# A change to a kernel

A Trainium2 kernel in Tile for eight cores. Each change is traced through the code before it is run; then its result is given, and at the end why.

## The inputs

From the reference program:

~~~python
D_MODEL = 1024
BATCH = 1
SEQ = 1024
DEPTH = 1
N_HEADS_DIFF = 8
HEAD_DIM_DIFF = 64
V_DIM_DIFF = 2 * HEAD_DIM_DIFF
Q_BLOCK = 128
N_HEADS_GLA = 4
KEY_DIM_GLA = D_MODEL // 2 // N_HEADS_GLA
VAL_DIM_GLA = D_MODEL // N_HEADS_GLA
GLA_RANK = 16
GLA_TAU = 16.0
GLA_CHUNK = 64
N_GROUPS = 4
EXPERTS_PER_GROUP = 8
N_EXPERTS = N_GROUPS * EXPERTS_PER_GROUP
TOP_K_IN_GROUP = 2
D_EXPERT = D_MODEL // 2
MOE_BLOCK = 128
LN_EPS = 1e-5
DEEPNORM_ALPHA = (2.0 * DEPTH) ** 0.25
DEEPNORM_BETA = (8.0 * DEPTH) ** -0.25
W_QA = N_HEADS_DIFF * 2 * HEAD_DIM_DIFF
W_KA = N_HEADS_DIFF * 2 * HEAD_DIM_DIFF
W_VA = N_HEADS_DIFF * V_DIM_DIFF
W_QB = N_HEADS_GLA * KEY_DIM_GLA
W_KB = N_HEADS_GLA * KEY_DIM_GLA
W_VB = N_HEADS_GLA * VAL_DIM_GLA
W_GB = N_HEADS_GLA * VAL_DIM_GLA
W_AB = GLA_RANK
W_GATES = 2 * D_MODEL
IN_WIDTHS = (W_QA, W_KA, W_VA, W_QB, W_KB, W_VB, W_GB, W_AB, W_GATES)
D_IN = W_QA + W_KA + W_VA + W_QB + W_KB + W_VB + W_GB + W_AB + W_GATES
~~~

## The kernel

This version passes the check below. Parts that the changes do not touch are left out, as marked.

~~~python
from contextlib import ExitStack
from concourse import bass, mybir
from concourse.masks import make_identity
from concourse.kernels.custom_comms.mesh import (
    tile_mesh_allgather_device,
    tile_mesh_alltoall_device,
)
G8 = [list(range(8))]
W8 = ("core_a", "core_b", "hbm")
BF = mybir.dt.bfloat16
F16 = mybir.dt.float16
F32 = mybir.dt.float32
I32 = mybir.dt.int32
A = mybir.ActivationFunctionType
OP = mybir.AluOpType
AX = mybir.AxisListType
ET = mybir.EngineType
EPS = 1e-5
ALPHA = 2.0 ** 0.25
# ... lines 20 to 26 left out
def kernel(tc, ins, outs):
    nc = tc.nc
    V, S, P, T = nc.vector, nc.scalar, nc.gpsimd, nc.tensor
# ... lines 30 to 35 left out
    with es:
        dram = es.enter_context(tc.tile_pool(name="dram", bufs=1, space=bass.MemoryType.DRAM))
        cp = es.enter_context(tc.sbuf_pool(name="const", bufs=1))
        sp2 = es.enter_context(tc.sbuf_pool(name="small2", bufs=2))
        big = es.enter_context(tc.sbuf_pool(name="big", bufs=1))
        ps = es.enter_context(tc.psum_pool(name="ps", bufs=1))
        def B(off_kb, shape, dt, name):
            return big.tile(shape, dt, name=name, offset=int(off_kb * KB))
        def PS(bank, shape, dt, name):
            return ps.tile(shape, dt, name=name, offset=2 * KB * bank)
        mmc = [0]
        def mm(shape, dt=F32):
            mmc[0] ^= 1
            return PS(mmc[0], shape, dt, f"mm{mmc[0]}")
        x_sb = cp.tile([128, 1024], BF, name="x_sb")
# ... lines 51 to 66 left out
        ident = cp.tile([128, 128], BF, name="ident")
# ... lines 68 to 70 left out
        u_all = dram.tile([1024, 1024], BF, name="u_all")
        y_part = dram.tile([1024, 1024], BF, name="y_part")
# ... lines 73 to 78 left out
        V.tensor_copy(out=cf[:], in_=ccol[:])
        ce = cp.tile([128, 1], F32, name="ce")
        S.activation(ce[:], cf[:], A.Tanh, scale=0.5)
        V.tensor_scalar(out=ce[:], in0=ce[:], scalar1=0.5, scalar2=0.5, op0=OP.mult, op1=OP.add)
        cond = cp.tile([128, 1], BF, name="cond")
        V.tensor_tensor(out=cond[:], in0=cf[:], in1=ce[:], op=OP.mult)
        def ln_stats(src, tag):
# ... lines 86 to 88 left out
            mv = sp2.tile([128, 2], F32, name="lnmv")
            V.bn_aggr(out=mv[:], in_=st[:].rearrange("p a b -> p (a b)"))
            rs = sp2.tile([128, 1], F32, name="lnrs")
# ... lines 92 to 94 left out
        mv, rs = ln_stats(x_sb, "ln1")
        xh = B(126.5, [128, 1024], BF, "xh")
        V.tensor_scalar(out=xh[:], in0=x_sb[:], scalar1=mv[:, 0:1], scalar2=rs[:], op0=OP.subtract, op1=OP.mult)
# ... lines 98 to 107 left out
        V.tensor_copy(out=adap[:, 0:16], in_=ps_a[:, 0:16])
        adaR = B(181.75, [128, 8, 16], F32, "adaR")
        with tc.collective(replica_groups=G8, shared_outs=[adaR[:], u[:]], sems=2) as cc:
            s0, s1 = cc.sems
            cc.remote_dma_broadcast_einops(adaR[:], adap[:, 0:16], remote_sem=s0, repeat="R p f -> S p R f")
            cc.remote_dma_broadcast_einops(u[:].rearrange("p r k t -> p r (k t)"), xhT[:], remote_sem=s1, repeat="R p f -> S p R f")
# ... lines 114 to 117 left out
            cc.wait_inc(s0, 16, acquire=[adaR[:]])
            cc.wait_inc(s1, 16, acquire=[u[:]])
        for q in range(1, 3):
            nc.sync.dma_start(out=wada[:, 2048 * q:2048 * q + 2048], in_=ins["w_ada"][0, :, 2048 * q:2048 * q + 2048])
        for at, off in ((0, 2048), (128, 4096), (272, 5120)):
# ... lines 123 to 142 left out
        with tc.issue_after(sent.ins), tc.issue_after(xh_done.ins):
# ... lines 144 to 177 left out
            tri = cp.tile([128, 128], BF, name="tri")
# ... lines 179 to 183 left out
            ones = cp.tile([128, 128], BF, name="ones")
# ... lines 185 to 191 left out
        V.tensor_copy(out=badT[:], in_=ps_b[:])
        V.tensor_reduce(out=adaT[:, 0:16], in_=adaR[:].rearrange("p r j -> p j r"), axis=AX.X, op=OP.add)
        V.tensor_tensor(out=adaT[:, 0:16], in0=adaT[:, 0:16], in1=badT[:, 0:16], op=OP.add)
        V.tensor_scalar(out=sc1p[:], in0=adaT[:, 8:16], scalar1=1.0, scalar2=None, op0=OP.add)
        for hh in range(2):
# ... lines 197 to 202 left out
        wg = B(0, [128, 4, 8, 512], BF, "wg")
# ... lines 204 to 252 left out
        wu = B(80, [128, 4, 8, 512], BF, "wu")
        wd = B(112, [128, 4, 4, 1024], BF, "wd")
        P.tensor_scalar(out=ggr[:], in0=ggr[:], scalar1=0.5, scalar2=None, op0=OP.mult)
        live = {}
# ... lines 257 to 268 left out
        def half(hh):
            return slice(512 * hh, 512 * hh + 512)
        def mmt(bank, key, shape, dt=F32):
# ... lines 272 to 299 left out
        def _(b, sl):
            p_ = mmt(sl["mm"][0], ("tok", b), [128, 512])
            for k in range(8):
                T.matmul(p_[:, 0:400], lhsT=u[:, b, k, :], rhs=w_tok[:, k, :], start=(k == 0), stop=(k == 7))
        @family("tka")
        def _(b, sl):
            p_ = live["tok", b]
            S.copy(Vv[:, b, :], p_[:, 0:272])
            t = sp2.tile([128, 128], F32, name="tg")
            S.activation(t[:], p_[:, 272:400], A.Tanh, scale=0.5)
# ... lines 310 to 318 left out
        def _(sl):
            V.tensor_tensor(out=lprod[:, 0, :], in0=lamt[:, 0, :], in1=lamt[:, 1, :], op=OP.mult)
            V.tensor_tensor(out=lprod[:, 1, :], in0=lamt[:, 2, :], in1=lamt[:, 3, :], op=OP.mult)
            V.tensor_reduce(out=lsum[:], in_=lprod[:], axis=AX.X, op=OP.add)
        @task("sv2")
        def _(sl):
            S.activation(lsum[:], lsum[:], A.Exp)
        @task("sv3")
        def _(sl):
            V.tensor_tensor(out=nlam[:], in0=lsum[:, 1:2], in1=lsum[:, 0:1], op=OP.subtract)
# ... lines 329 to 333 left out
        def _(ic, sl):
            i, c = divmod(ic, 10)
            L = 128 * (i + 1)
            if c == 0:
                live["su", i] = sp2.tile([128, 2], F32, name="su")
            p_ = PS(2 + 2 * c, [128, 512 if i < 4 else 1024], F32, f"S{c}")
            nh = (L + 511) // 512
            for hh in range(nh):
                e = min(L, 512 * hh + 512)
                last = hh == nh - 1
                T.matmul(p_[:, 512 * hh:e], lhsT=qA[c][:, 128 * i:128 * i + 128], rhs=kA[c][:, 512 * hh:e], start=True, stop=not last)
                if last:
                    T.matmul(p_[:, L - 128:L], lhsT=ident[:], rhs=cmask[:], start=False, stop=True)
            live["S", ic] = p_
        @family("M")
        def _(ic, sl):
            L = 128 * (ic // 10 + 1)
            nm = sp2.tile([128, 1], F32, name=f"nm{ic % 10}")
            V.tensor_reduce(out=nm[:], in_=live["S", ic][:, 0:L], axis=AX.X, op=OP.max, negate=True)
            live["nm", ic] = nm
        @family("E")
        def _(ic, sl):
# ... lines 356 to 361 left out
            S.activation(pt[:, 0:L], live.pop(("S", ic))[:, 0:L], A.Exp, bias=live.pop(("nm", ic))[:], accum_out=live["su", i][:, c:c + 1])
            live["P", ic] = pt
        @family("BL")
        def _(i, sl):
            L = 128 * (i + 1)
            su = live["su", i]
            r = sp2.tile([128, 2], F32, name="r")
            V.reciprocal(out=r[:], in_=su[:])
            cn = sp2.tile([128, 1], F32, name="cn")
# ... lines 371 to 373 left out
            V.scalar_tensor_tensor(out=at[:, 0:L], in0=live.pop(("P", 10 * i + 1))[:, 0:L], scalar=cn[:], in1=live.pop(("P", 10 * i))[:, 0:L], op0=OP.mult, op1=OP.add)
            live["at", i], live["r", i] = at, r
        @family("LM")
        def _(i, sl):
            lim = sp2.tile([128, 2], F32, name="lim")
            P.tensor_tensor(out=lim[:], in0=big2[:], in1=live.pop(("su", i))[:, 0:1].to_broadcast([128, 2]), op=OP.mult)
            r2 = sp2.tile([128, 1], F32, name="r2")
# ... lines 381 to 383 left out
        def _(i, sl):
            pt_ = PS(6, [128, 1024], BF, "tp")
            at = live.pop(("at", i))
            for j in range(i + 1):
                T.transpose(pt_[:, 128 * j:128 * j + 128], at[:, 128 * j:128 * j + 128], ident[:])
            live["tp", i] = pt_
        @family("C")
        def _(i, sl):
# ... lines 392 to 394 left out
            S.copy(aT[:, 0:L], live.pop(("tp", i))[:, 0:L])
            live["aT", i] = aT
        @family("PV")
        def _(i, sl):
            po = PS(7, [128, 128], F32, "po")
            aT = live.pop(("aT", i))
            for j in range(i + 1):
                T.matmul(po[:], lhsT=aT[:, 128 * j:128 * j + 128], rhs=Vv[:, j, 0:128], start=(j == 0), stop=(j == i))
            live["po", i] = po
        @family("OC")
        def _(i, sl):
            lim = live.pop(("lim", i))
            oc = sp2.tile([128, 128], F32, name="oc")
# ... lines 408 to 410 left out
        def _(i, sl):
            jk = sp2.tile([128, 128], F32, name="jk")
            sq = sp2.tile([128, 4], F32, name="sq")
            S.activation(jk[:], live["oc", i][:], A.Square, scale=live["r2", i][:], accum_out=sq[:, 0:1])
            live["sq", i] = sq
        @family("PW")
        def _(i, sl):
# ... lines 418 to 420 left out
            P.tensor_scalar(out=sq[:, 2:3], in0=sq[:, 0:1], scalar1=3.4028235e38 * 2.0 ** -20, scalar2=live.pop(("r2", i))[:], op0=OP.is_lt, op1=OP.mult)
# ... lines 422 to 427 left out
        def _(sl):
            p_ = mmt(sl["mm"][0], "dt", [16, 1024], BF)
            for b in range(8):
                T.transpose(p_[:, 128 * b:128 * b + 128], Vv[:, b, 256:272], ident[:])
        @task("da")
        def _(sl):
            live["abT"] = B(174.75, [16, 1024], BF, "abT")
            S.copy(live["abT"][:], live.pop("dt")[:])
        @family("dl")
        def _(hh, sl):
            q_ = mmt(sl["mm"][0], ("dl", hh), [128, 512])
            T.matmul(q_[:], lhsT=walp[:], rhs=live["abT"][:, half(hh)], start=True, stop=True)
        @family("db")
        def _(hh, sl):
            S.activation(az[:, half(hh)], live["dl", hh][:], A.Abs, bias=balf[:])
        @family("dz")
        def _(hh, sl):
            S.activation(z[:, half(hh)], live.pop(("dl", hh))[:], A.Identity, bias=balf[:])
        @task("dlog")
        def _(sl):
            S.activation(az[:], az[:], A.Exp, scale=-1.0)
            S.activation(az[:], az[:], A.Ln, bias=1.0)
        @task("ds1")
        def _(sl):
            V.scalar_tensor_tensor(out=z[:], in0=z[:], scalar=0.0, in1=az[:], op0=OP.min, op1=OP.subtract)
        @task("ds2")
        def _(sl):
            V.tensor_tensor_scan(out=Gc[:].rearrange("p c t -> p (c t)"), data0=rst[:], data1=z[:], initial=0.0, op0=OP.mult, op1=OP.add)
        @task("ds3")
        def _(sl):
            V.tensor_tensor(out=D[:], in0=Gc[:], in1=Gc[:, :, 31:32].to_broadcast([128, 16, 64]), op=OP.subtract)
# ... lines 459 to 462 left out
        def _(sl):
            S.activation(az[:], D[:].rearrange("p c t -> p (c t)"), A.Exp, scale=-1.0 / 16)
        @task("de2")
        def _(sl):
            S.activation(Ac[:], Gc[:, :, 63], A.Exp, scale=1.0 / 16)
            S.activation(Bc[:], D[:, :, 63], A.Exp, scale=1.0 / 16)
            S.activation(Cc[:], Gc[:, :, 31], A.Exp, scale=1.0 / 16)
        @task("de3")
        def _(sl):
            S.activation(z[:], D[:].rearrange("p c t -> p (c t)"), A.Exp, scale=1.0 / 16)
        for j, (nm_, w_) in enumerate((("ga", w_ga), ("gb", w_gb))):
            fams[nm_] = lambda hh, sl, w_=w_, nm_=nm_: chunk(w_, nm_, hh, sl)
            fams[nm_ + "e"] = lambda hh, sl, j=j, nm_=nm_: S.activation(gT[:, 4 * hh:4 * hh + 4, j, :], live.pop((nm_, hh))[:].rearrange("p (b t) -> p b t", t=128), A.Tanh, scale=0.5, bias=bgn[:, j:j + 1])
# ... lines 476 to 478 left out
        def _(hh, sl):
            V.tensor_tensor(out=kd[:, half(hh)], in0=live.pop(("kb", hh))[:], in1=az[:, half(hh)], op=OP.mult)
        @family("qbe")
        def _(hh, sl):
            V.scalar_tensor_tensor(out=qd[:, half(hh)], in0=live.pop(("qb", hh))[:], scalar=128.0 ** -0.5, in1=z[:, half(hh)], op0=OP.mult, op1=OP.mult)
        @family("gf")
        def _(q, sl):
            p_ = mmt(sl["mm"][0], ("gf", q), [128, 512], BF)
            for jj in range(4):
                b = 4 * q + jj
                T.transpose(p_[:, 128 * jj:128 * jj + 128], kd[:, 128 * b:128 * b + 128], ident[:])
        @family("gc")
        def _(q, sl):
# ... lines 492 to 496 left out
            S.copy(live["kt"][:, half(q)], live.pop(("gf", q))[:])
        @family("gk")
        def _(q, sl):
            kt = live["kt"]
            for hh in range(2):
                p_ = mmt(sl["mm"][hh], ("gk", q, hh), [128, 4, 128])
                for jj in range(4):
                    b = 4 * q + jj
                    T.matmul(p_[:, jj, :], lhsT=kt[64 * hh:64 * hh + 64, 128 * b:128 * b + 128], rhs=Vv[64 * hh:64 * hh + 64, b, 128:256], start=True, stop=True)
        @family("gv")
        def _(q, sl):
            kvv = live["kvb"][:].rearrange("p (b two) v -> p two b v", two=2)
            Bcv = Bc[:].rearrange("p (b two) -> p two b", two=2)
            for hh in range(2):
                V.tensor_tensor(out=kvv[:, hh, 4 * q:4 * q + 4, :], in0=live.pop(("gk", q, hh))[:], in1=Bcv[:, hh, 4 * q:4 * q + 4].rearrange("p (c o) -> p c o", o=1).to_broadcast([128, 4, 128]), op=OP.mult)
# ... lines 512 to 520 left out
        def _(q, sl):
            lo, hi = ((0, 7), (7, 15))[q]
            n = hi - lo
            e = V if q else P
            e.tensor_tensor(out=live["cs"][:, lo:hi, :], in0=live["St"][:, lo:hi, :], in1=Cc[:, lo + 1:hi + 1].rearrange("p (c o) -> p c o", o=1).to_broadcast([128, n, 128]), op=OP.mult)
        @family("gi")
        def _(q, sl):
            p_ = mmt(sl["mm"][0], ("gi", q), [128, 4, 128])
            for jj in range(4):
                s_ = slice(128 * (4 * q + jj), 128 * (4 * q + jj) + 128)
                T.matmul(p_[:, jj, :], lhsT=kd[:, s_], rhs=qd[:, s_], start=True, stop=True)
        @family("gm")
        def _(q, sl):
            if "am" not in live:
                live["am"] = B(180.75, [128, 8, 128], BF, "am")
            V.tensor_tensor(out=live["am"][:, 4 * q:4 * q + 4, :], in0=live.pop(("gi", q))[:], in1=gmask[:].rearrange("p (o t) -> p o t", o=1).to_broadcast([128, 4, 128]), op=OP.mult)
        @family("go")
        def _(q, sl):
            cs = live["cs"]
            p_ = mmt(sl["mm"][0], ("go", q), [128, 4, 128])
            for jj in range(4):
                b = 4 * q + jj
                T.matmul(p_[:, jj, :], lhsT=live["am"][:, b, :], rhs=Vv[:, b, 128:256], start=True, stop=False, skip_group_check=True)
                for hh in range(2):
                    cix = 2 * b + hh
                    if cix > 0:
                        T.matmul(p_[64 * hh:64 * hh + 64, jj, :], lhsT=qd[:, 64 * cix:64 * cix + 64], rhs=cs[:, cix - 1, :], start=False, stop=True, skip_group_check=True)
        @family("gq")
        def _(q, sl):
            for jj in range(4):
                jk = sp2.tile([128, 128], F32, name="jk")
                S.activation(jk[:], live["go", q][:, jj, :], A.Square, accum_out=sssq[:, 4 * q + jj:4 * q + jj + 1])
# ... lines 553 to 556 left out
        def _(sl):
            sv_ = sssq[:].rearrange("p (b o) -> p b o", o=1)
            V.tensor_copy(out=SNDb[:, :, 128:129], in_=sv_)
            return V.tensor_tensor(out=SNDb[:, :, 129:130], in0=sv_, in1=SNDb[:, :, 128:129], op=OP.subtract)
# ... lines 561 to 571 left out
"""
        def ada_take():
            V.tensor_reduce(out=adaT[:, 16:48], in_=adaR2[:].rearrange("p r j -> p j r"), axis=AX.X, op=OP.add)
# ... lines 575 to 578 left out
            V.tensor_tensor(out=alo[:], in0=adaT[:, 16:48], in1=ahi[:], op=OP.subtract)
        res_slots = {"m": "mm", "P": "P", "a": "at", "A": "aT"}
        with tc.collective(replica_groups=G8, shared_outs=[gts[:], adaR2[:], RCV[:], RCVb[:]], sems=4) as cc:
            sg_, s2, s0, s1 = cc.sems
            @task("gts")
            def _(sl):
                cc.remote_dma_broadcast_einops(gts[:], gT[:].rearrange("p b j t -> p b (j t)"), remote_sem=sg_, rearrange="R P S F -> S P R F")
                cc.remote_dma_broadcast_einops(adaR2[:], adap[:, 16:48], remote_sem=s2, repeat="R p f -> S p R f")
            with tc.manual_schedule(engines={ET.PE, ET.Activation, ET.DVE}):
                ps_a2 = PS(7, [128, 48], F32, "po")
                for j in range(16, 48):
                    T.matmul(ps_a2[:, j:j + 1], lhsT=wada[:, 128 * j:128 * j + 128], rhs=cond[:], start=True, stop=True)
# ... lines 591 to 604 left out
            cc.remote_dma_broadcast_einops(RCV[:], SND[:], remote_sem=s0, rearrange="R P S F -> S P R F")
            cc.remote_dma_broadcast_einops(RCVb[:], SNDb[:], remote_sem=s1, rearrange="R P S F -> S P R F")
            for t in (wu, wd):
                for g in range(4):
                    tc.keep_in_program_order(P.memset(t[0:1, g, 0, 0:1], 0.0))
            cc.wait_inc(s2, 16, acquire=[adaR2[:]])
            cc.wait_inc(sg_, 16, acquire=[gts[:]])
            cc.wait_inc(s0, 16, acquire=[RCV[:]])
            cc.wait_inc(s1, 16, acquire=[RCVb[:]])
        rows = {}
        for j, nm in enumerate(["ln1_g", "ln1_b", "ln2_g", "ln2_b"]):
            t = B(144 + 2 * j, [128, 1024], BF, "row_" + nm)
            nc.sync.dma_start(out=t[:], in_=ins[nm][0].partition_broadcast(128))
            rows[nm] = t
        load_expert(wu, "w_up_e", 8)
        load_expert(wd, "w_down_e", 4)
        arow = [B(152 + 4 * q, [128, 1024], F32, f"arow{q}") for q in range(4)]
        g1row, sh2row, sc2row, g2row = arow
        def spread(q, banks):
            for half_, bank in enumerate(banks):
                p_ = PS(bank, [128, 512], F32, f"sp{bank}")
                for jj in range(4):
                    k = 8 * q + 4 * half_ + jj
                    T.matmul(p_[:, 128 * jj:128 * jj + 128], lhsT=ahi[:, k:k + 1].to_broadcast([128, 128]), rhs=ident[:], start=True, stop=False)
                    T.matmul(p_[:, 128 * jj:128 * jj + 128], lhsT=alo[:, k:k + 1].to_broadcast([128, 128]), rhs=ident[:], start=False, stop=True)
                S.copy(arow[q][:, half(half_)], p_[:])
# ... lines 631 to 640 left out
        lo_, hi_ = slice(0, cut), slice(cut, 1024)
        def branch(q, j, w, src):
            p_ = PS(2 + 2 * q + j, [128, 4, 128], F32, f"br{q}{j}")
            for jj in range(4):
                n = 4 * q + jj
                for k in range(8):
                    T.matmul(p_[:, jj, :], lhsT=w[:, k, 128 * n:128 * n + 128], rhs=src[:, k, :], start=(k == 0), stop=(k == 7))
            pab[q, j] = p_
        def stats(src, done):
            st = sp2.tile([128, 2, 6], F32, name="lnst")
            for hh in range(2):
                done(hh)
                V.bn_stats(out=st[:, hh, :], in_=src[:, half(hh)])
            mv = sp2.tile([128, 2], F32, name="lnmv")
            V.bn_aggr(out=mv[:], in_=st[:].rearrange("p a b -> p (a b)"))
            rs = sp2.tile([128, 2], F32, name="lnrs2")
            P.tensor_scalar(out=rs[:, 0:1], in0=mv[:, 1:2], scalar1=EPS, scalar2=None, op0=OP.add)
            P.tensor_tensor(out=rs[:, 0:1], in0=rs[:, 0:1], in1=neghalf[:, 0:1], op=OP.pow)
            P.tensor_scalar(out=rs[:, 1:2], in0=mv[:, 0:1], scalar1=rs[:, 0:1], scalar2=-1.0, op0=OP.mult, op1=OP.mult)
            return mv, rs
        def norm_affine(out, src, mv, rs, grow, brow, tmp):
            S.activation(tmp[:, hi_], src[:, hi_], A.Identity, scale=rs[:, 0:1], bias=rs[:, 1:2])
            P.tensor_tensor(out=tmp[:, hi_], in0=tmp[:, hi_], in1=grow[:, hi_], op=OP.mult)
            P.tensor_tensor(out=out[:, hi_], in0=tmp[:, hi_], in1=brow[:, hi_], op=OP.add)
            for c_ in (half(0), slice(512, cut)):
                V.scalar_tensor_tensor(out=tmp[:, c_], in0=src[:, c_], scalar=mv[:, 0:1], in1=grow[:, c_], op0=OP.subtract, op1=OP.mult)
                V.scalar_tensor_tensor(out=out[:, c_], in0=tmp[:, c_], scalar=rs[:, 0:1], in1=brow[:, c_], op0=OP.mult, op1=OP.add)
        with tc.manual_schedule(engines={ET.PE, ET.Activation, ET.DVE}):
            ada_take()
            spread(0, (0, 1))
            for hf in range(2):
                p_ = PS(6 + hf, [128, 512], BF, f"oat{hf}")
                for jj in range(4):
                    T.transpose(p_[:, 128 * jj:128 * jj + 128], RCV[:, 4 * hf + jj, 0:128], ident[:])
                o_ = oaT[:, 4 * hf:4 * hf + 4, :].rearrange("p k t -> p (k t)")
                if hf == 0:
                    S.copy(o_, p_[:])
# ... lines 678 to 682 left out
            V.tensor_reduce(out=rs4[:], in_=ssq8[:].rearrange("p (h two) -> p h two", two=2), axis=AX.X, op=OP.add)
            P.tensor_scalar(out=rs4[:], in0=rs4[:], scalar1=1.0 / 256, scalar2=EPS, op0=OP.mult, op1=OP.add)
            P.tensor_tensor(out=rs4[:], in0=rs4[:], in1=neghalf[:], op=OP.pow)
            for h in range(4):
                V.tensor_scalar(out=diag[:, h, :], in0=ident[:], scalar1=rs4[:, h:h + 1], scalar2=None, op0=OP.mult)
            for hf in range(2):
                p_ = PS(6 + hf, [128, 512], F32, f"obt{hf}")
                for jj in range(4):
                    k = 4 * hf + jj
                    T.matmul(p_[:, 128 * jj:128 * jj + 128], lhsT=RCVb[:, k, 0:128], rhs=diag[:, k // 2, :], start=True, stop=True)
                o_ = obT[:, 4 * hf:4 * hf + 4, :].rearrange("p k t -> p (k t)")
                if hf == 0:
                    S.copy(o_, p_[:])
                else:
                    V.tensor_copy(out=o_, in_=p_[:])
            for q in range(2):
                V.scalar_tensor_tensor(out=ta[q][:], in0=gts[:, 4 * q:4 * q + 4, 0:128], scalar=1.0, in1=pab[q, 0][:], op0=OP.add, op1=OP.mult)
            spread(1, (0, 1))
            branch(0, 1, wbb, obT)
            branch(1, 1, wbb, obT)
            for q in range(2):
                V.scalar_tensor_tensor(out=tb[q][:], in0=gts[:, 4 * q:4 * q + 4, 128:256], scalar=1.0, in1=pab[q, 1][:], op0=OP.add, op1=OP.mult)
                V.tensor_tensor(out=mixT[:, 4 * q:4 * q + 4, :], in0=ta[q][:], in1=tb[q][:], op=OP.add)
            spread(2, (6, 7))
            py = [PS(hh, [128, 512], F32, f"mm{hh}") for hh in range(2)]
            for kk, hh in ((0, 0), (0, 1), (4, 0), (4, 1)):
                for k in range(kk, kk + 4):
                    T.matmul(py[hh][:], lhsT=mixT[:, k, :], rhs=wo[:, k, half(hh)], start=(k == 0), stop=(k == 7))
            spread(3, (4, 5))
            h1 = B(178, [128, 1024], F32, "h1")
            def h1_half(hh):
                V.tensor_tensor(out=h1[:, half(hh)], in0=py[hh][:], in1=g1row[:, half(hh)], op=OP.mult)
                V.scalar_tensor_tensor(out=h1[:, half(hh)], in0=x_sb[:, half(hh)], scalar=ALPHA, in1=h1[:, half(hh)], op0=OP.mult, op1=OP.add)
            mv, rs = stats(h1, h1_half)
            x1 = B(168, [128, 1024], F32, "x1")
            norm_affine(x1, h1, mv, rs, rows["ln1_g"], rows["ln1_b"], h1)
            mv, rs = stats(x1, lambda hh: None)
            u2 = B(174, [128, 1024], BF, "u2")
            norm_affine(u2, x1, mv, rs, sc2row, sh2row, h1)
        Wt = cp.tile([128, 8, 4], F32, name="Wt")
        Wt2 = cp.tile([128, 8, 4], F32, name="Wt2")
        Wd = cp.tile([128, 8, 4], F32, name="Wd")
        lg = cp.tile([128, 36], F32, name="lg")
        ngm = cp.tile([128, 1], F32, name="ngm")
        eg = cp.tile([128, 4], F32, name="eg")
        gw = cp.tile([128, 1], F32, name="gw")
        pen = cp.tile([128, 4], F32, name="pen")
        elm = cp.tile([128, 4, 8], F32, name="elm")
        m8 = cp.tile([128, 8], F32, name="m8")
        w12 = cp.tile([128, 4], F32, name="w12")
        u2T = B(172, [128, 8, 128], BF, "u2T")
        with tc.collective(replica_groups=G8, shared_outs=[u_all[:, :], Wd[:]], sems=3) as cc:
            s0, s1, s2 = cc.sems
            n0 = cc.remote_dma_broadcast_einops(u_all[:, 0:512], u2[:, 0:512], remote_sem=s0, repeat="R p f -> S (R p) f")
            with tc.manual_schedule(engines={ET.PE, ET.Activation, ET.DVE}):
                for hf in range(2):
                    p_ = PS(6 + hf, [128, 512], BF, f"u2t{hf}")
                    for jj in range(4):
                        k = 4 * hf + jj
                        T.transpose(p_[:, 128 * jj:128 * jj + 128], u2[:, 128 * k:128 * k + 128], ident[:])
                    o_ = u2T[:, 4 * hf:4 * hf + 4, :].rearrange("p k t -> p (k t)")
                    if hf == 0:
                        S.copy(o_, p_[:])
                    else:
                        V.tensor_copy(out=o_, in_=p_[:])
                pl = PS(2, [128, 36], F32, "pl")
                for k in range(8):
                    T.matmul(pl[:], lhsT=u2T[:, k, :], rhs=wrt[:, k, :], start=(k == 0), stop=(k == 7))
                V.tensor_tensor(out=lg[:], in0=pl[:], in1=brt[:], op=OP.add)
                V.tensor_reduce(out=ngm[:], in_=lg[:, 0:4], axis=AX.X, op=OP.max, negate=True)
                S.activation(eg[:], lg[:, 0:4], A.Exp, bias=ngm[:], accum_out=gw[:])
                V.tensor_scalar(out=pen[:], in0=lg[:, 0:4], scalar1=ngm[:], scalar2=0.0, op0=OP.add, op1=OP.is_equal)
                V.tensor_scalar(out=pen[:], in0=pen[:], scalar1=-1.0, scalar2=1e30, op0=OP.add, op1=OP.mult)
                V.tensor_tensor(out=elm[:], in0=lg[:, 4:36].rearrange("p (g j) -> p g j", g=4), in1=pen[:].rearrange("p (g o) -> p g o", o=1).to_broadcast([128, 4, 8]), op=OP.add)
                V.max(out=m8[:], in_=elm[:].rearrange("p g j -> p (g j)"))
                V.tensor_tensor(out=w12[:, 2:3], in0=m8[:, 1:2], in1=m8[:, 0:1], op=OP.subtract)
                S.activation(w12[:, 2:3], w12[:, 2:3], A.Exp)
                V.scalar_tensor_tensor(out=w12[:, 0:1], in0=w12[:, 2:3], scalar=1.0, in1=gw[:], op0=OP.add, op1=OP.mult)
                V.reciprocal(out=w12[:, 0:1], in_=w12[:, 0:1])
                V.tensor_tensor(out=w12[:, 1:2], in0=w12[:, 0:1], in1=w12[:, 2:3], op=OP.mult)
                elv = elm[:].rearrange("p g j -> p j g")
                V.tensor_scalar(out=Wt[:], in0=elv, scalar1=m8[:, 0:1], scalar2=w12[:, 0:1], op0=OP.is_equal, op1=OP.mult)
                V.tensor_scalar(out=Wt2[:], in0=elv, scalar1=m8[:, 1:2], scalar2=w12[:, 1:2], op0=OP.is_equal, op1=OP.mult)
                wt_done = V.tensor_tensor(out=Wt[:], in0=Wt[:], in1=Wt2[:], op=OP.add)
            cc.remote_dma_broadcast_einops(Wd[:], Wt[:], remote_sem=s1, rearrange="R P S F -> S P R F")
            n2 = cc.remote_dma_broadcast_einops(u_all[:, 512:1024], u2[:, 512:1024], remote_sem=s2, repeat="R p f -> S (R p) f")
# ... lines 769 to 951 stand in the diff
~~~

## The check

Each version is built for the chip and then run in the instruction-level simulator with its race detector on. The run must end, and the outputs must be finite and agree with the reference within bounds. A version can fail by a data race, a semaphore race, a deadlock, NaN or inf, wrong values, a read of memory that it has not written, or a refusal by the build. The simulator fills memory that was never written with NaN and refuses most reads of bytes that still belong to an earlier tile. Tile gives a tile its slot at its first write; tiles of one tag take their slots in the order in which the code first writes them, while other ready work may be reordered; a deadlock over slots is found when the kernel is built. The race detector takes semaphore waits and drains, with what follows from them, as order. Queue order serves between TensorE's matmuls and transposes, except in the row-tile case below; on another engine it does not order a compute instruction's write after an earlier compute instruction's read, whatever the distance. It also counts as data races, when nothing orders them, two engines on one PSUM bank and 32-partition quadrant, reads included; two matmuls from different row tiles of one tiling mode into one bank and quadrant; and two Pool instructions in which different Q7 cores both read or both write the same 16 partitions, the cores being counted from each operand's start partition. A wait on an engine's compute instruction covers its earlier compute instructions. Most reads of SBUF or PSUM bytes last written under another tensor's name are refused, padding included.

## Change 1, to the kernel above

~~~diff
--- before.py
+++ after.py
@@ -769,183 +769,200 @@
             cc.wait_inc(s1, 16, acquire=[Wd[:]])
             cc.wait_inc(s0, n0, acquire=[u_all[:, 0:512]])
             cc.wait_inc(s2, n2, acquire=[u_all[:, 512:1024]])
+        N_PASS = 4
         ifr = cp.tile([128, 128], BF, name="ifr")
         P.iota(ifr[:], pattern=[[1, 128]], base=0, channel_multiplier=0, allow_small_or_imprecise_dtypes=True)
-        if32 = cp.tile([128, 32], F32, name="if32")
-        P.iota(if32[:], pattern=[[1, 32]], base=0, channel_multiplier=0, allow_small_or_imprecise_dtypes=True)
-        gb8 = cp.tile([128, 4], F32, name="gb8")
-        P.iota(gb8[:], pattern=[[1024, 4]], base=0, channel_multiplier=0, allow_small_or_imprecise_dtypes=True)
-        jb = cp.tile([1, 4, 8], F32, name="jb")
-        P.iota(jb[:], pattern=[[0, 4], [128, 8]], base=0, channel_multiplier=0, allow_small_or_imprecise_dtypes=True)
+        ift = cp.tile([128, N_PASS, 4, 2], F32, name="ift")
+        P.iota(ift[:], pattern=[[256, N_PASS], [1024, 4], [128, 2]], base=0, channel_multiplier=0, allow_small_or_imprecise_dtypes=True)
+        gb8 = cp.tile([1, 8, 4], BF, name="gb8")
+        P.iota(gb8[:], pattern=[[0, 8], [1024, 4]], base=0, channel_multiplier=0, allow_small_or_imprecise_dtypes=True)
+        jb = cp.tile([1, N_PASS, 4, 2], F32, name="jb")
+        P.iota(jb[:], pattern=[[256, N_PASS], [0, 4], [128, 2]], base=0, channel_multiplier=0, allow_small_or_imprecise_dtypes=True)
         vals = cp.tile([128, 8, 4], BF, name="vals")
         P.iota(vals[:, :, 0:1], pattern=[[0, 8], [0, 1]], base=0, channel_multiplier=1, allow_small_or_imprecise_dtypes=True)
-        P.iota(vals[:, :, 1:2], pattern=[[1, 8], [0, 1]], base=1, channel_multiplier=0, allow_small_or_imprecise_dtypes=True)
-        one32 = cp.tile([128, 4, 8], F32, name="one32")
-        V.memset(one32[:], 1.0)
-        V.memset(one32[:, :, 0:1], 0.0)
+        P.iota(vals[:, :, 1:2], pattern=[[128, 8], [0, 1]], base=2048, channel_multiplier=0, allow_small_or_imprecise_dtypes=True)
         xg = [B(32 + 2 * j, [128, 1024], BF, f"xg{j}") for j in range(8)]
-        xTg = [B(48 + 8 * j, [128, 8, 512], BF, f"xTg{j}") for j in range(2)]
-        hT = B(64, [128, 4, 512], BF, "hT")
-        sgt = [B(68 + j, [128, 512], BF, f"sgt{j}") for j in range(2)]
-        yr = [B(70 + 2 * j, [128, 1024], BF, f"yr{j}") for j in range(4)]
+        xTg = [B(48 + 4 * j, [128, 8, 256], BF, f"xTg{j}") for j in range(2)]
+        hT = [B(56 + 2 * j, [128, 4, 256], BF, f"hT{j}") for j in range(2)]
+        sgt = [B(60 + j, [128, 2, 256], BF, f"sgt{j}") for j in range(2)]
+        yr = [B(62 + 2 * j, [128, 1024], BF, f"yr{j}") for j in range(8)]
         for t in xg:
             P.memset(t[:], 0.0)
-        with tc.issue_after(wt_done.ins):
-            for t in sgt:
-                V.memset(t[:], 0.0)
-            V.memset(hT[:], 0.0)
+        pgu = [PS(j, [128, 2, 256], F32, f"pgu{j}") for j in range(4)]
         M = cp.tile([128, 8, 4], BF, name="M")
-        V.tensor_scalar(out=M[:], in0=Wd[:], scalar1=0.0, scalar2=None, op0=OP.is_gt)
         wtk = cp.tile([128, 8, 1], F32, name="wtk")
-        V.tensor_reduce(out=wtk[:, :, 0], in_=Wd[:], axis=AX.X, op=OP.add)
-        V.tensor_copy(out=vals[:, :, 2:3], in_=wtk[:])
-        V.tensor_tensor(out=vals[:, :, 3:4], in0=wtk[:], in1=vals[:, :, 2:3], op=OP.subtract)
-        pcnt = PS(7, [128, 256], F32, "pcnt")
+        pcnt = PS(7, [128, 128], F32, "pcnt")
         Mf = M[:].rearrange("p b g -> p (b g)")
-        T.matmul(pcnt[:, 0:32], lhsT=tri[:], rhs=Mf, start=True, stop=True)
-        T.matmul(pcnt[:, 32:64], lhsT=ones[:], rhs=Mf, start=True, stop=True)
-        tot = cp.tile([128, 4, 8], F32, name="tot")
-        V.tensor_copy(out=tot[:], in_=pcnt[:, 32:64].rearrange("p (b g) -> p g b", g=4))
-        scn = cp.tile([128, 4, 8], F32, name="scn")
-        V.tensor_tensor_scan(out=scn[:].rearrange("p g b -> p (g b)"), data0=one32[:].rearrange("p g b -> p (g b)"), data1=tot[:].rearrange("p g b -> p (g b)"), initial=0.0, op0=OP.mult, op1=OP.add)
-        ex = cp.tile([128, 4, 8], F32, name="ex")
-        V.tensor_tensor(out=ex[:], in0=scn[:], in1=tot[:], op=OP.subtract)
         pos = cp.tile([128, 8, 4], F32, name="pos")
-        V.tensor_tensor(out=pos[:], in0=pcnt[:, 0:32].rearrange("p (b g) -> p b g", g=4), in1=ex[:].rearrange("p g b -> p b g"), op=OP.add)
-        V.tensor_tensor(out=pos[:], in0=pos[:], in1=gb8[:].rearrange("p (o g) -> p o g", o=1).to_broadcast([128, 8, 4]), op=OP.add)
-        V.tensor_tensor(out=pos[:], in0=pos[:], in1=M[:], op=OP.mult)
         posb = cp.tile([128, 8], F32, name="posb")
-        V.tensor_reduce(out=posb[:], in_=pos[:], axis=AX.X, op=OP.add)
-        posi = cp.tile([128, 8], I32, name="posi")
-        V.tensor_scalar(out=posi[:], in0=posb[:], scalar1=-1.0, scalar2=None, op0=OP.add)
-        pj = cp.tile([128, 2, 8], I32, name="pj")
-        V.tensor_scalar(out=pj[:, 0, :], in0=posi[:], scalar1=7, scalar2=None, op0=OP.arith_shift_right)
-        V.tensor_scalar(out=pj[:, 1, :], in0=posi[:], scalar1=127, scalar2=None, op0=OP.bitwise_and)
-        pjf = cp.tile([128, 2, 8], F32, name="pjf")
-        V.tensor_copy(out=pjf[:], in_=pj[:])
+        pin = cp.tile([128, 8], F32, name="pin")
+        pti = cp.tile([128, 8], F32, name="pti")
         OHp = B(174, [128, 8, 128], BF, "OHp")
-        OHi = cp.tile([128, 8, 32], BF, name="OHi")
-        Vt = B(176, [128, 8, 32, 4], BF, "Vt")
-        def colb(ap, shape):
-            return ap.to_broadcast(shape)
-        V.tensor_tensor(out=OHi[:], in0=if32[:].rearrange("p (o i) -> p o i", o=1).to_broadcast([128, 8, 32]), in1=pjf[:, 0, :].rearrange("p (b o) -> p b o", o=1).to_broadcast([128, 8, 32]), op=OP.is_equal)
-        for b in range(8):
-            V.tensor_scalar(out=OHp[:, b, :], in0=ifr[:], scalar1=pjf[:, 1, b:b + 1], scalar2=None, op0=OP.is_equal)
-        for q in range(4):
-            V.tensor_tensor(out=Vt[:, :, :, q], in0=OHi[:], in1=vals[:, :, q:q + 1].to_broadcast([128, 8, 32]), op=OP.mult)
-        for b in range(8):
-            T.matmul(pcnt[:, 128:256], lhsT=OHp[:, b, :], rhs=Vt[:, b].rearrange("p i c -> p (i c)"), start=(b == 0), stop=(b == 7))
-        sv = cp.tile([128, 32, 4], F32, name="sv")
-        V.tensor_copy(out=sv[:].rearrange("p i c -> p (i c)"), in_=pcnt[:, 128:256])
-        idf = cp.tile([128, 32], F32, name="idf")
-        V.tensor_scalar(out=idf[:], in0=sv[:, :, 1], scalar1=-1.0, scalar2=128.0, op0=OP.add, op1=OP.mult)
-        sidx = cp.tile([128, 32], I32, name="sidx")
-        V.tensor_tensor(out=sidx[:], in0=idf[:], in1=sv[:, :, 0], op=OP.add)
-        wsl = cp.tile([128, 32], F32, name="wsl")
-        V.tensor_tensor(out=wsl[:], in0=sv[:, :, 2], in1=sv[:, :, 3], op=OP.add)
-        ri = cp.tile([1, 48], I32, name="ri")
+        OHi = cp.tile([128, 8, 8], BF, name="OHi")
+        Vt = cp.tile([128, 8, 8, 4], BF, name="Vt")
+        sidx = [cp.tile([128, 8], I32, name=f"sidx{p}") for p in range(2)]
+        wsl = [cp.tile([128, 8], F32, name=f"wsl{p}") for p in range(2)]
         cg = cp.tile([1, 4], F32, name="cg")
-        V.tensor_copy(out=cg[:], in_=scn[0:1, :, 7])
-        V.tensor_scalar(out=ri[:, 0:4], in0=cg[:], scalar1=1.0, scalar2=512.0, op0=OP.max, op1=OP.min)
-        cg2 = cp.tile([1, 4], F32, name="cg2")
-        V.tensor_scalar(out=cg2[:], in0=cg[:], scalar1=-512.0, scalar2=1.0, op0=OP.add, op1=OP.max)
-        V.tensor_copy(out=ri[:, 4:8], in_=cg2[:])
-        V.tensor_reduce(out=ri[:, 8:9], in_=cg[:], axis=AX.X, op=OP.max)
-        act = cp.tile([1, 4, 8], F32, name="act")
-        V.tensor_tensor(out=act[:], in0=jb[:], in1=cg[:].rearrange("p (g o) -> p g o", o=1).to_broadcast([1, 4, 8]), op=OP.is_lt)
-        V.tensor_scalar(out=ri[:, 16:48], in0=act[:].rearrange("p g j -> p (g j)"), scalar1=511.0, scalar2=1.0, op0=OP.mult, op1=OP.add)
+        cgp = cp.tile([1, 4], F32, name="cgp")
+        act = cp.tile([1, N_PASS, 4, 2], F32, name="act")
+        ri = cp.tile([1, 12 * N_PASS + 8], I32, name="ri")
+        r_n, r_t, r_c = 0, 4 * N_PASS, 12 * N_PASS
+        def slots_of(p):
+            V.tensor_tensor(out=OHi[:], in0=ift[:, p].rearrange("p (o g) j -> p o (g j)", o=1).to_broadcast([128, 8, 8]), in1=pti[:].rearrange("p (b o) -> p b o", o=1).to_broadcast([128, 8, 8]), op=OP.is_equal)
+            for q in range(4):
+                V.tensor_tensor(out=Vt[:, :, :, q], in0=OHi[:], in1=vals[:, :, q:q + 1].to_broadcast([128, 8, 8]), op=OP.mult)
+        def slots_done(p):
+            ps_ = PS(6, [128, 8, 4], F32, "pslot")
+            for b in range(8):
+                T.matmul(ps_[:], lhsT=OHp[:, b, :], rhs=Vt[:, b], start=(b == 0), stop=(b == 7))
+            sv = sp2.tile([128, 8, 4], F32, name="sv")
+            V.tensor_copy(out=sv[:], in_=ps_[:])
+            V.scalar_tensor_tensor(out=sidx[p % 2][:], in0=sv[:, :, 1], scalar=-2048.0, in1=sv[:, :, 0], op0=OP.add, op1=OP.add)
+            V.tensor_tensor(out=wsl[p % 2][:], in0=sv[:, :, 2], in1=sv[:, :, 3], op=OP.add)
         why = "counts lie in 0..1024 by construction"
-        pu = [PS(2 + j, [128, 512], F32, f"pu{j}") for j in range(2)]
-        for t in pu:
-            S.copy(t[:], x_sb[:, 0:512])
+        def load_pe(col, hi):
+            return nc.values_load(ri[0:1, col:col + 1], engines=[ET.PE], min_val=1, max_val=hi, skip_runtime_bounds_check_because=why)
         scat = []
         def gather(p, g):
-            for j in range(4):
-                i = 8 * g + 4 * p + j
-                t = xg[(4 * g + j) % 8]
-                P.indirect_dma_start(out=t[:], out_offset=None, in_=u_all[:, :], in_offset=bass.IndirectOffsetOnAxis(ap=sidx[:, i:i + 1], axis=0), bounds_check=1023, oob_is_err=False)
-        def expert_in(p, g):
+            for j in range(2):
+                i = 2 * g + j
+                P.indirect_dma_start(out=xg[i][:], out_offset=None, in_=u_all[:, :], in_offset=bass.IndirectOffsetOnAxis(ap=sidx[p % 2][:, i:i + 1], axis=0), bounds_check=1023, oob_is_err=False)
+        def expert_in(g):
             xt = xTg[g % 2]
-            for j in range(4):
-                t = xg[(4 * g + j) % 8]
-                p_ = PS(4 + j % 2, [128, 1024], BF, f"tx{j % 2}")
+            for j in range(2):
+                p_ = PS(4 + j, [128, 1024], BF, f"tx{j}")
                 for k in range(8):
-                    T.transpose(p_[:, 128 * k:128 * k + 128], t[:, 128 * k:128 * k + 128], ident[:])
+                    T.transpose(p_[:, 128 * k:128 * k + 128], xg[2 * g + j][:, 128 * k:128 * k + 128], ident[:])
                 pv = p_[:].rearrange("p (k t) -> p k t", k=8)
-                S.copy(xt[:, 0:4, 128 * j:128 * j + 128], pv[:, 0:4, :])
-                V.tensor_copy(out=xt[:, 4:8, 128 * j:128 * j + 128], in_=pv[:, 4:8, :])
-        def expert(p, g):
-            n_v = nc.values_load(ri[0:1, 4 * p + g:4 * p + g + 1], engines=[ET.PE, ET.Activation], min_val=1, max_val=512, skip_runtime_bounds_check_because=why)
-            rp, ra = T.shape_register(0), S.shape_register(0)
+                if j == 0:
+                    S.copy(xt[:, :, 0:128], pv)
+                else:
+                    V.tensor_copy(out=xt[:, :, 128:256], in_=pv)
+        def expert_up(g, n_v):
+            rp = T.shape_register(0)
             T.move_shape([rp], [[(1, n_v)]])
-            S.move_shape([ra], [[(1, n_v)]])
             xt = xTg[g % 2]
-            for m in range(4):
-                pg = mm([128, 512])
-                for (dst, w) in ((pg, wg), (pu[m % 2], wu)):
-                    for k in range(8):
-                        T.matmul(dst[:].shape_from_register(rp), lhsT=w[:, g, k, 128 * m:128 * m + 128], rhs=xt[:, k, :].shape_from_register(rp), start=(k == 0), stop=(k == 7))
-                sg = sgt[m % 2]
-                S.activation(sg[:].shape_from_register(ra), pg[:].shape_from_register(ra), A.Silu)
-                V.tensor_tensor(out=hT[:, m, :], in0=sg[:], in1=pu[m % 2][:], op=OP.mult)
-        def expert_down(p, g):
-            for j in (3, 2, 1, 0):
-                i = 8 * g + 4 * p + j
-                n2 = nc.values_load(ri[0:1, 16 + i:17 + i], engines=[ET.PE, ET.Activation, ET.DVE], min_val=1, max_val=512, skip_runtime_bounds_check_because=why)
-                rp2, ra2, rv2 = T.shape_register(1 + j % 2), S.shape_register(1 + j % 2), V.shape_register(j % 2)
-                T.move_shape([rp2], [[(1, n2)]])
-                S.move_shape([ra2], [[(1, n2)]])
-                V.move_shape([rv2], [[(1, n2)]])
-                yt = yr[j]
+            for mh in range(2):
+                pg, pu = pgu[2 * mh], pgu[2 * mh + 1]
+                for m2 in range(2):
+                    m = 2 * mh + m2
+                    for dst, w in ((pg, wg), (pu, wu)):
+                        for k in range(8):
+                            T.matmul(dst[:, m2, :].shape_from_register(rp), lhsT=w[:, g, k, 128 * m:128 * m + 128], rhs=xt[:, k, :].shape_from_register(rp), start=(k == 0), stop=(k == 7))
+                S.activation(sgt[mh][:], pg[:], A.Silu)
+                V.tensor_tensor(out=hT[g % 2][:, 2 * mh:2 * mh + 2, :], in0=sgt[mh][:], in1=pu[:], op=OP.mult)
+        def expert_down(p, g, n2s):
+            for j in range(2):
+                i = 2 * g + j
+                rp = T.shape_register(1 + j)
+                T.move_shape([rp], [[(1, n2s[j])]])
+                yt = yr[i]
                 for hh in range(2):
-                    p_ = PS(6 + hh, [128, 512], F32, f"py{hh}")
+                    p_ = py_[hh]
                     for k in range(4):
-                        T.matmul(p_[:].shape_from_register(rp2), lhsT=hT[:, k, 128 * j:128 * j + 128], rhs=wd[:, g, k, 512 * hh:512 * hh + 512].shape_from_register(rp2), start=(k == 0), stop=(k == 3))
+                        T.matmul(p_[:].shape_from_register(rp), lhsT=hT[g % 2][:, k, 128 * j:128 * j + 128], rhs=wd[:, g, k, half(hh)].shape_from_register(rp), start=(k == 0), stop=(k == 3))
                     if hh == 0:
-                        S.activation(yt[:, 0:512].shape_from_register(ra2), p_[:].shape_from_register(ra2), A.Copy, scale=wsl[:, i:i + 1])
+                        S.activation(yt[:, half(hh)], p_[:], A.Copy, scale=wsl[p % 2][:, i:i + 1])
                     else:
-                        V.tensor_scalar(out=yt[:, 512:1024].shape_from_register(rv2), in0=p_[:].shape_from_register(rv2), scalar1=wsl[:, i:i + 1], scalar2=None, op0=OP.mult)
-                sc_i = P.indirect_dma_start(out=y_part[:, :], out_offset=bass.IndirectOffsetOnAxis(ap=sidx[:, i:i + 1], axis=0), in_=yt[:], in_offset=None, bounds_check=1023, oob_is_err=False)
+                        V.tensor_scalar(out=yt[:, half(hh)], in0=p_[:], scalar1=wsl[p % 2][:, i:i + 1], scalar2=None, op0=OP.mult)
+                sc_i = P.indirect_dma_start(out=y_part[:, :], out_offset=bass.IndirectOffsetOnAxis(ap=sidx[p % 2][:, i:i + 1], axis=0), in_=yt[:], in_offset=None, bounds_check=1023, oob_is_err=False)
                 if p == 0:
                     if scat:
                         tc.declare_no_dep(sc_i.ins, group="scatter", reason="disjoint rows")
                     tc.add_to_no_dep_group("scatter", sc_i.ins)
                     scat.append(sc_i)
-        for t in yr:
-            S.copy(t[:], x_sb[:])
-        def expert_pass(p):
-            gather(p, 0)
-            gather(p, 1)
-            expert_in(p, 0)
+        py_ = {}
+        with tc.manual_schedule(engines={ET.PE, ET.Activation, ET.DVE}):
+            for t in pgu:
+                S.copy(t[:].rearrange("p a n -> p (a n)"), x_sb[:, 0:512])
+            V.tensor_scalar(out=M[:], in0=Wd[:], scalar1=0.0, scalar2=None, op0=OP.is_gt)
+            T.matmul(pcnt[:, 0:32], lhsT=ones[0:1, :], rhs=gb8[:].rearrange("p b g -> p (b g)"), start=True, stop=False, skip_group_check=True)
+            T.matmul(pcnt[:, 0:32], lhsT=tri[:], rhs=Mf, start=False, stop=False, skip_group_check=True)
+            for d in range(1, 8):
+                T.matmul(pcnt[:, 4 * d:32], lhsT=ones[:], rhs=Mf[:, 0:32 - 4 * d], start=False, stop=(d == 7), skip_group_check=True)
+            V.tensor_reduce(out=wtk[:, :, 0], in_=Wd[:], axis=AX.X, op=OP.add)
+            V.tensor_copy(out=vals[:, :, 2:3], in_=wtk[:])
+            V.tensor_tensor(out=vals[:, :, 3:4], in0=wtk[:], in1=vals[:, :, 2:3], op=OP.subtract)
+            V.tensor_tensor(out=pos[:], in0=pcnt[:, 0:32].rearrange("p (b g) -> p b g", g=4), in1=M[:], op=OP.mult)
+            V.tensor_reduce(out=posb[:], in_=pos[:], axis=AX.X, op=OP.add)
+            pc2 = PS(6, [128, 4], F32, "pc2")
+            for b in range(8):
+                T.matmul(pc2[:], lhsT=ones[:], rhs=Mf[:, 4 * b:4 * b + 4], start=(b == 0), stop=(b == 7))
+            V.tensor_scalar(out=pin[:], in0=posb[:], scalar1=-1.0, scalar2=128.0, op0=OP.add, op1=OP.mod)
+            V.scalar_tensor_tensor(out=pti[:], in0=posb[:], scalar=-1.0, in1=pin[:], op0=OP.add, op1=OP.subtract)
+            slots_of(0)
+            for b in range(8):
+                V.tensor_scalar(out=OHp[:, b, :], in0=ifr[:], scalar1=pin[:, b:b + 1], scalar2=None, op0=OP.is_equal)
+            S.copy(cg[:], pc2[0:1, :])
+            slots_done(0)
+            for p in range(N_PASS):
+                V.tensor_scalar(out=cgp[:], in0=cg[:], scalar1=-256.0 * p, scalar2=1.0, op0=OP.add, op1=OP.max)
+                V.tensor_scalar(out=ri[:, r_n + 4 * p:r_n + 4 * p + 4], in0=cgp[:], scalar1=256.0, scalar2=None, op0=OP.min)
+            V.tensor_tensor(out=act[:], in0=jb[:], in1=cg[:].rearrange("p (o g e) -> p o g e", o=1, e=1).to_broadcast([1, N_PASS, 4, 2]), op=OP.is_lt)
+            V.tensor_scalar(out=ri[:, r_t:r_t + 8 * N_PASS], in0=act[:].rearrange("p a g j -> p (a g j)"), scalar1=511.0, scalar2=1.0, op0=OP.mult, op1=OP.add)
+            V.tensor_copy(out=ri[:, r_c:r_c + 4], in_=cg[:])
+            V.tensor_reduce(out=ri[:, r_c + 4:r_c + 5], in_=cg[:], axis=AX.X, op=OP.max)
             for g in range(4):
-                expert(p, g)
+                gather(0, g)
+            n_v = [load_pe(r_n + g, 256) for g in range(4)]
+            n_2 = [load_pe(r_t + i, 512) for i in range(8)]
+            for hh in range(2):
+                py_[hh] = PS(6 + hh, [128, 512], F32, f"py{hh}")
+            S.copy(py_[0][:], x_sb[:, 0:512])
+            V.tensor_copy(out=py_[1][:], in_=x_sb[:, 0:512])
+            expert_in(0)
+            for g in range(4):
+                expert_up(g, n_v[g])
                 if g + 1 < 4:
-                    expert_in(p, g + 1)
-                if g + 2 < 4:
-                    gather(p, g + 2)
-                expert_down(p, g)
-        expert_pass(0)
-        mx = nc.values_load(ri[0:1, 8:9], min_val=0, max_val=1024, skip_runtime_bounds_check_because=why)
-        with tc.If(mx > 512):
-            expert_pass(1)
+                    expert_in(g + 1)
+                expert_down(0, g, n_2[2 * g:2 * g + 2])
+        def count_of(col):
+            return nc.values_load(ri[0:1, col:col + 1], min_val=0, max_val=1024, skip_runtime_bounds_check_because=why)
+        mx = count_of(r_c + 4)
+        with tc.If(mx > 256):
+            for p in range(1, N_PASS):
+                slots_of(p)
+                slots_done(p)
+                for g in range(4):
+                    c_g = count_of(r_c + g)
+                    with tc.If(c_g > 256 * p):
+                        gather(p, g)
+                        expert_in(g)
+                        expert_up(g, load_pe(r_n + 4 * p + g, 256))
+                        expert_down(p, g, [load_pe(r_t + 8 * p + 2 * g + j, 512) for j in range(2)])
         yR = B(32, [128, 8, 1024], BF, "yR")
+        h2 = B(178, [128, 1024], F32, "h2")
+        ob = B(176, [128, 1024], BF, "ob")
+        oall = B(48, [128, 8, 1024], BF, "oall")
         fence_t = cp.tile([1, 8], F32, name="fence_t")
         fence = P.memset(fence_t[:], 0.0)
         for sc_i in scat:
             tc.add_manual_dep(fence.ins, sc_i.ins.name, mybir.DependencyInfo(mybir.DependencyClass.Sync, mybir.DependencyReason.DATA), reason="all rows written")
         with tc.issue_after(fence.ins):
-            tile_mesh_alltoall_device(tc, yR[:], y_part[:, :], "R (S t) d -> S t R d", replica_groups=G8)
-        h2 = B(178, [128, 1024], F32, "h2")
+            with tc.collective(replica_groups=G8, shared_outs=[yR[:]], sems=2) as cc:
+                sems = cc.sems
+                for hh in range(2):
+                    cc.remote_dma_broadcast_einops(yR[:, :, half(hh)], y_part[:, half(hh)], remote_sem=sems[hh], rearrange="R (S t) d -> S t R d")
+                for hh in range(2):
+                    cc.wait_inc(sems[hh], 16, acquire=[yR[:, :, half(hh)]])
+        with tc.manual_schedule(engines={ET.PE, ET.Activation, ET.DVE}):
+            py2 = []
+            for hh in range(2):
+                p_ = PS(hh, [128, 512], F32, f"mm{hh}")
+                for r_ in range(8):
+                    T.matmul(p_[:], lhsT=ident[:], rhs=yR[:, r_, half(hh)], start=(r_ == 0), stop=(r_ == 7))
+                py2.append(p_)
+            def h2_half(hh):
+                V.tensor_tensor(out=h2[:, half(hh)], in0=py2[hh][:], in1=g2row[:, half(hh)], op=OP.mult)
+                V.scalar_tensor_tensor(out=h2[:, half(hh)], in0=x1[:, half(hh)], scalar=ALPHA, in1=h2[:, half(hh)], op0=OP.mult, op1=OP.add)
+            mv, rs = stats(h2, h2_half)
+            norm_affine(ob, h2, mv, rs, rows["ln2_g"], rows["ln2_b"], h2)
+        ov = outs[0][0].rearrange("(r p) f -> p r f", p=128)
+        with tc.collective(replica_groups=G8, shared_outs=[oall[:]], sems=2) as cc:
+            sems = cc.sems
+            for hh in range(2):
+                cc.remote_dma_broadcast_einops(oall[:, :, half(hh)], ob[:, half(hh)], remote_sem=sems[hh], repeat="R p f -> S p R f")
+            for hh in range(2):
+                cc.wait_inc(sems[hh], 16, acquire=[oall[:, :, half(hh)]])
         for hh in range(2):
-            sl_ = slice(512 * hh, 512 * hh + 512)
-            p_ = PS(hh, [128, 512], F32, f"mm{hh}")
-            for r_ in range(8):
-                T.matmul(p_[:], lhsT=ident[:], rhs=yR[:, r_, sl_], start=(r_ == 0), stop=(r_ == 7))
-            V.tensor_tensor(out=h2[:, sl_], in0=p_[:], in1=g2row[:, sl_], op=OP.mult)
-            V.scalar_tensor_tensor(out=h2[:, sl_], in0=x1[:, sl_], scalar=ALPHA, in1=h2[:, sl_], op0=OP.mult, op1=OP.add)
-        mv, rs = stats(h2, lambda hh: None)
-        ob = B(176, [128, 1024], BF, "ob")
-        norm_affine(ob, h2, mv, rs, rows["ln2_g"], rows["ln2_b"], h2)
-        oall = B(48, [128, 8, 1024], BF, "oall")
-        tile_mesh_allgather_device(tc, oall[:], ob[:], "R p f -> S p R f", replica_groups=G8)
-        nc.sync.dma_start(out=outs[0][0].rearrange("(r p) f -> p r f", p=128), in_=oall[:])
+            nc.sync.dma_start(out=ov[:, :, half(hh)], in_=oall[:, :, half(hh)])
~~~

### Trace

1. Hunks in diff order.
 - Constants: `if32`, `one32` go; `ift` [128,4,4,2], `gb8` [1,8,4] BF and `jb` [1,4,4,2] arrive; `vals` column 1 becomes 128b+2048.
 - `big` tiles: `xTg` at 48 and 52, `hT` at 56 and 58, `sgt` at 60 and 61, `yr` 62 to 78 KiB. `pgu` takes PSUM banks 0 to 3.
 - Routing: `pcnt` bank 7, `pc2` bank 6, `pslot` bank 6, `sidx`/`wsl` in two copies, `ri` 56 wide.
 - Experts: `gather`, `expert_in` (banks 4, 5), `expert_up` (banks 0 to 3), `expert_down` through `py_` (banks 6, 7).
 - Schedule: pass 0 in a manual block, passes 1 to 3 under `tc.If(mx > 256)` with inner Ifs.
 - Tail: two-half collectives for `yR` and `oall`, a manual block for the second norm, two output DMAs.

2. Positions. The first `pcnt` matmul has K=1, `start=True`, and writes 1024g into all 32 columns; `tri` then adds into the same columns. For d=1, `pcnt[:, 4:32]` gains `Mf[:, 0:28]`; for d=4, columns 16:32 gain `Mf[:, 0:16]`; for d=7, columns 28:32 gain `Mf[:, 0:4]`. Block b thus receives blocks 0 to b-1. Does a one-row operand beside a 128-row operand make a row-tile clash? Both start at partition 0 and they are not different row tiles of one mode. The Trainium skill's PSUM page says a matmul without `first_mm` adds where the bit is set; all 32 columns were set by the first. The values 0, 1024, 2048 and 3072 are exact in bf16.

3. Unselected tokens. `posb` is 0, so -1 enters `mod`. If mod gives 127, `pti` is -128 and matches no `ift` entry. If it gives -1, `pti` is 0 but `pin` is -1 and `OHp` is zero. Both yield no slot, so the sign convention does not matter.

4. Slot values. `vals` column 1 runs 2048, 2176, …, 2944, all multiples of 16, exact in bf16 in that range. An occupied slot gives 128b + partition after `scalar=-2048.0`; an empty one gives -2048, negative just as the former -128 was. With `oob_is_err=False` it is skipped in the same way, and `xg` keeps its memset zeros or earlier finite rows.

5. `ri` indices. `r_n` covers 0..15, `r_t` 16..47, `r_c` 48..52 of 56. For p=3, g=3, j=1 the load is 16+24+6+1 = 47, the last `act` entry. The order of `act` is (p, g, j), which agrees with `r_t + 8 * p + 2 * g + j`.

6. Partial PSUM writes read in full. `S.activation(sgt[mh][:], pg[:], A.Silu)` reads 2×256 columns although the matmuls may write only n of each. `pgu` is prefilled by `S.copy` from `x_sb`, each tile 2 × 256 × 4 = 2048 bytes. Does the second half's `start=True` harm the first half? The first half's eight-matmul group has ended, and only bits are cleared, not data. The `py_` tiles likewise are filled with 512 columns before use. No NaN source here.

7. SBUF offsets. `yr[7]` ends at 78 and `wu` begins at 80. `xg` ends at 48, `xTg` at 56, `hT` at 60, `sgt` at 62. `OHp` at 174 to 176 replaces `u2`, whose last use is the sends in the previous collective. `h2` at 178 and `ob` at 176 are first written after the experts. `oall` at 48 to 64 is first written after all expert accesses. No overlap stays alive on both sides.

8. Bank 6 in pass 0. Order: `pc2` matmuls, `S.copy(cg[:], pc2[0:1, :])`, then `slots_done(0)` with `ps_ = PS(6, [128, 8, 4], F32, "pslot")`, read by `V.tensor_copy(out=sv[:], in_=ps_[:])`. Only after that `py_[hh] = PS(6 + hh, [128, 512], F32, f"py{hh}")` is made, and `S.copy(py_[0][:], x_sb[:, 0:512])` is its first write. Each tile's last access precedes the next tile's first write, so the handover in pass 0 works. Bank 7 goes from `pcnt` to `py1` in the same way.

9. Bank 6 in pass 1. The old code made a fresh `PS(6 + hh, …, f"py{hh}")` at each use. The new `expert_down` says `p_ = py_[hh]`, so a single `py0` tile lives from its prefill to its last use in pass 3. Between these uses, `slots_done(1)` asks for `PS(6, …, "pslot")`, a new tile on the same 2 KiB. Can it get its place? A tile's release depends on all its accessors, and `py_[0]` has further accessors in `expert_down(1, g, …)`. The `pslot` first write, the matmul with `lhsT=OHp[:, b, :]`, therefore waits for those accesses.

10. Could those later accesses go first? Follow them back: the `py_[0]` matmul of p=1 reads `hT`, made from `xTg`, made from `xg`, filled by `gather(1, g)` through `sidx[1]`, written from `sv`, read from `pslot`. So `pslot` waits for `py0` to be released, and `py0`'s last use waits for `pslot`. The loop repeats for p=2 with `pslot` between the pass-1 and pass-3 uses of `py0`. Reordering cannot break a data-dependence cycle.

11. Does the runtime condition spare it? `tc.If(mx > 256)` decides whether instructions run, but its body is traced and given slots when the kernel is built. Token counts do not enter. Banks 0 to 5 show no twin: `pgu` is alone on 0 to 3 until `mm0` and `mm1` at the tail, and `tx0` and `tx1` are made anew each time.

12. Tail, briefly. `yR` and `oall` halves each have their own semaphore and a 16 wait. `fence` waits on the eight pass-0 scatters through explicit dependencies, and pass-1 to 3 scatters sit inside the If before it. `py2` on banks 0 and 1 follows the last `pgu` use. No fault emerges in these printed lines.

13. Weighing. The routing arithmetic and the partial writes hold. The long-lived `py_[0]` sharing bank 6 with each pass's `pslot` is a cycle present on every schedule and met while building. The forecast is a slot deadlock at build. The remaining doubt is whether tiles with a fixed offset are released by the same rule; were they not, pass 0 alone might well run clean.

Verdict before the run: it deadlocks (chance of passing: 14 in 100).

### Result

The version deadlocked.

~~~text
concourse.bass_interp.DeadlockException: Deadlock detected!
Tile pslot_2339 (needed by I-2340, InstMatmult from kernel.py::817) is waiting for a slot of tag 'offset=12288 bytes=2048 bufs=1 align_bytes=32' of pool 'ps' (bufs=1); all of that tag's slots are held by py0_1829.
If the tiles on a line above must be live at the same time, raise bufs= for their tag or give some of them another tag.
If tiles on the same bytes must be live at the same time, give one of them other bytes, for example with offset= or a larger ring window.
Core 0, ins I-2341, InstMatmult from kernel.py::817 deadlocked waiting for instruction I-2340, InstMatmult from kernel.py::817 to start in instruction I-2341
Core 0, ins I-2342, InstMatmult from kernel.py::817 deadlocked waiting for instruction I-2341, InstMatmult from kernel.py::817 to start in instruction I-2342
Core 0, ins I-2349, InstTensorCopy from kernel.py::819 deadlocked waiting for instruction I-2347, InstMatmult from kernel.py::817 to complete in instruction I-2349
Core 0, ins I-2350, InstTensorScalarPtr from kernel.py::820 deadlocked waiting for instruction I-2349, InstTensorCopy from kernel.py::819 to complete in instruction I-2350
Core 0, ins I-2351, InstTensorTensor from kernel.py::821 deadlocked waiting for instruction I-2349, InstTens
~~~

## Trying a fix

Steps 9 and 10 found it: `pslot_2339` is `slots_done(1)`'s tile, blocked at I-2340; `offset=12288` is bank 6, held by `py0_1829`. Only `pslot` must move. Bank 4's `tx0` is remade per call and finished before each `slots_done`; `pc2` precedes `py0`, so it stays.

~~~diff
--- before.py
+++ after.py
@@ -813,5 +813,5 @@
                 V.tensor_tensor(out=Vt[:, :, :, q], in0=OHi[:], in1=vals[:, :, q:q + 1].to_broadcast([128, 8, 8]), op=OP.mult)
         def slots_done(p):
-            ps_ = PS(6, [128, 8, 4], F32, "pslot")
+            ps_ = PS(4, [128, 8, 4], F32, "pslot")
             for b in range(8):
                 T.matmul(ps_[:], lhsT=OHp[:, b, :], rhs=Vt[:, b], start=(b == 0), stop=(b == 7))
~~~

Each `pslot` now follows the last copy out of an earlier bank 4 tile and is read into `sv` before the next `tx0`, so no use of either tile waits on itself. `py0` and `py1` keep banks 6 and 7 through all passes. All 128 bytes per partition of `pslot` are written before the read, and no space is added. The remaining risk is a fault in the Ifs or the tail that the build stop hid, which weighs moderately. Chance of passing: 72 in 100.

The patched version stopped with an error in the simulator.

~~~text
concourse.bass_interp.WorkerFailure: Worker process crashed during simulation: 1 (exit code 1), 2 (exit code 1), 3 (exit code 1), 4 (exit code 1), 6 (exit code 1), 7 (exit code 1)
Worker 1 raised NotImplementedError: DVE TensorScalarPtr wait:S[DVE_88]>=218 out=[dt.float32@pin_1685_set:[[8, 128], [1, 8]]] in=[dt.float32@posb_1684_set:[[8, 128], [1, 8]], -1, 128] op0=AluOpType.add reverse0=False op1=AluOpType.mod reverse1=False apply_transpose=False is_tensor_scalar_addr=False is_scalar_tensor_tensor=False is_tensor_tensor_scan=False negate_second_output=False  update:S[DVE_88]++1 layer=timed_kernel: mod has no VectorE implementation on trn2 (neuron-cc rejects it); use GpSimd
(The other workers' errors are in this exception's `raised`, and on stderr.)
~~~

### A second try, on top of the first

The slot fault is gone: the version now builds and runs until worker 1 stops at `pin_1685`, an error the deadlock hid. Its `DVE TensorScalarPtr` adds -1 to `posb_1684` and applies mod 128, and `mod` has no VectorE implementation on trn2. The change brought this line in for the former shift and mask; step 3 checked only the sign of `mod`. A repair must supply `(posb - 1) mod 128` in float32. Integer -1 masked with 127 gives 127, so an unselected token gets `pti` = -128 and matches nothing in `ift`; others keep remainder 0 to 127. The message offers GpSimd, but the kernel before the change already ran this conversion, `bitwise_and` and copy to float32 on VectorE, so that path is taken. No other printed line uses `mod`.

~~~diff
--- before.py
+++ after.py
@@ -889,5 +889,9 @@
             for b in range(8):
                 T.matmul(pc2[:], lhsT=ones[:], rhs=Mf[:, 4 * b:4 * b + 4], start=(b == 0), stop=(b == 7))
-            V.tensor_scalar(out=pin[:], in0=posb[:], scalar1=-1.0, scalar2=128.0, op0=OP.add, op1=OP.mod)
+            posi = cp.tile([128, 8], I32, name="posi")
+            V.tensor_scalar(out=posi[:], in0=posb[:], scalar1=-1.0, scalar2=None, op0=OP.add)
+            posm = cp.tile([128, 8], I32, name="posm")
+            V.tensor_scalar(out=posm[:], in0=posi[:], scalar1=127, scalar2=None, op0=OP.bitwise_and)
+            V.tensor_copy(out=pin[:], in_=posm[:])
             V.scalar_tensor_tensor(out=pti[:], in0=posb[:], scalar=-1.0, in1=pin[:], op0=OP.add, op1=OP.subtract)
             slots_of(0)
~~~

The three VectorE instructions give `pin` the same remainders with operations that the passing kernel used, and `pti` still subtracts an exact float. The two new tiles take 64 bytes per partition, less than the routing tiles the change removed from `cp`. The stop came before the experts and the tail ran, so a race or a wrong value there could still appear; that is the main doubt. Chance of passing: 74 in 100.

The patched version passed the check.

The runs confirm that `pslot` on bank 4 ends the deadlock, already in the first try, and that the mask replaces `mod` acceptably; the mask was tested only together with the bank move, and the patched version was not run on a chip. The patch cures both faults for the check. `pslot` now has to take turns with `tx0` instead of `py0`. Making and filling `py_` afresh in each pass would be another place to mend.

## Why change 1 failed

The deciding rule is that a slot's next tile waits for the holder's release, which needs all of the holder's accesses. Here `pslot` of pass 1 waits for the last use of `py_[0]`, and the uses of `py_[0]` in pass 1, which the release needs too, need the `sidx` that is made from this `pslot`. Before the change, a fresh `py` tile at each use released bank 6, and the routing ran only once, ahead of the experts.

The second fault has its own rule, given by the simulator's message: on trn2 `mod` has no VectorE implementation. The earlier shift and mask had kept the kernel clear of it.

On a chip. The build stops while the instructions are being ordered, so no program exists and nothing reaches a chip.

The trace in hindsight. The forecast was right. Steps 9 and 10 decided it, step 8 rightly shows pass 0's handover working, and step 11 rightly sets the runtime condition aside. The message settles step 13's doubt: a tile with a fixed offset holds a slot with bufs=1 and is released by the same rule. What the trace did not ask is whether VectorE has `mod` at all: step 3 weighed only its result for -1. Step 13 is therefore wrong to say that the routing arithmetic holds and that pass 0 alone might well run clean: the `mod` stands in pass 0's routing and stops the run even without the deadlock.

To carry over. When a change brings in an operation new to the kernel, check that its engine has it: a stop at build can hide that it does not.
